# A change to a kernel

A Trainium2 kernel in Tile. Each change is traced through the code before it is run; then its result is given, and at the end why.

## The inputs

From the reference program:

~~~python
D_MODEL = 1024
BATCH = 1
SEQ = 512
DEPTH = 2
GRID_W = 64
CTX_LEN = 256
N_MIXERS = 2
BLK = 128
WINDOW = 128
ROPE_BASE = 10000.0
EPS = 1e-6
NEG_INF = -1e30
A_HEADS = 16
A_KV_HEADS = 4
A_GROUP = A_HEADS // A_KV_HEADS
A_HEAD_DIM = 64
A_WIDTH = A_HEADS * A_HEAD_DIM
A_KV_WIDTH = A_KV_HEADS * A_HEAD_DIM
A_IN = A_WIDTH + 2 * A_KV_WIDTH + A_WIDTH
B_HEADS = 16
B_NOPE = 64
B_ROPE = 32
B_V = 64
B_Q_RANK = 256
B_KV_RANK = 128
B_WIDTH = B_HEADS * B_V
B_IN = B_Q_RANK + B_KV_RANK + B_ROPE + B_WIDTH
CHUNK = 64
HEAD_DIM = 64
ROPE_THETA = 10000.0
A_Q_HEADS = (D_MODEL // 2) // HEAD_DIM
A_KV_HEADS_2 = A_Q_HEADS // 4
A_WINDOW = 128
A_PREV_CHUNKS = A_WINDOW // CHUNK
B_KEY_DIM = 128
B_VAL_DIM = 128
B_HEADS_2 = (D_MODEL // 2) // B_VAL_DIM
B_BLOCK = 32
C_HEADS = D_MODEL // HEAD_DIM
C_PREV_CHUNKS = 8
REL_CLIP = 128
D_FF = 2816
CONV_WIDTH = 3
A_Q_DIM = A_Q_HEADS * HEAD_DIM
A_KV_DIM = A_KV_HEADS_2 * HEAD_DIM
B_QK_DIM = B_HEADS_2 * B_KEY_DIM
ODD_IN = 3 * C_DIM
def setup_inputs(seed=0):
    out = dict(first_inputs(seed))
    for name, value in second_inputs(seed + 1).items():
        if name != "x":
            out[name + "_2"] = value
    return out
def setup_inputs(seed=0):
    import zlib
    import numpy as np
    out = dict(_drawn_inputs(seed))
    spreads = {}
    factors = {'norm_g_0': 4.621,
     'a_sinks_0': 8.0,
     'norm_g_1': 7.003,
     'b_q_norm_1': 8.0,
     'b_kv_norm_1': 4.59,
     'even_sinks_2': 8.0,
     'hgrn_norm_w_2': 3.477,
     'ffn_conv_b_2': 3.54}
    for name, (base, spread) in spreads.items():
        noise = np.random.default_rng([zlib.crc32(name.encode()), seed]).standard_normal(out[name].shape)
        drawn = base * np.exp(spread * noise) if base else spread * noise
        out[name] = __import__('jax').numpy.asarray(drawn.astype(out[name].dtype))
    for name, factor in factors.items():
        out[name] = (out[name] * factor).astype(out[name].dtype)
    return out
~~~

## The kernel

This version passes the check below. Parts that the changes do not touch are left out, as marked.

~~~python
from contextlib import ExitStack
import numpy as np
import concourse.bass as bass
import concourse.tile as tile
from concourse import mybir
F32 = mybir.dt.float32
F32R = mybir.dt.float32r
BF16 = mybir.dt.bfloat16
I32 = mybir.dt.int32
AF = mybir.ActivationFunctionType
ALU = mybir.AluOpType
AX = mybir.AxisListType
PSUM = bass.MemoryType.PSUM
P = 128
D = 1024
S = 512
# ... lines 17 to 36 left out
def _nat(w, ksub, cols):
# ... lines 38 to 40 left out
    for c in range(0, n, cols):
        for k in range(0, kc, ksub):
            out.append(np.ascontiguousarray(w3[k:k + ksub, :, c:c + cols].transpose(1, 0, 2)).reshape(P, -1))
# ... lines 44 to 99 left out
def _layout(x):
# ... lines 101 to 124 left out
    for g in range(4):
        hs = range(4 * g, 4 * g + 4)
        gq.append(np.concatenate([qh(h)[64:] for h in hs])[_halves(32, 4, True)])
        gq.append(np.concatenate([qh(4 * g)[:64], qh(4 * g + 1)[:64]]))
        gq.append(np.concatenate([qh(4 * g + 2)[:64], qh(4 * g + 3)[:64]]))
# ... lines 130 to 145 left out
    a["e_o"] = _nat(f("even_w_out_2")[0], 2, 512)
# ... lines 147 to 154 left out
    for l in (0, 1):
        w = f("ffn_w_up_2")[l]
        gr = []
        for m in range(NF):
            gr.append(np.arange(P * m, P * m + P))
            gr.append(2816 + np.arange(P * m, P * m + P))
        a[f"up{l}"] = _tiles(w, gr)
        a[f"dn{l}"] = _nat(f("ffn_w_down_2")[l], 2, 512)
        a[f"nw{l}"] = f("norm_w_2")[l]
# ... lines 164 to 166 left out
    for l in (0, 1):
        cp.append(np.concatenate([_cols(cw[l, j]) for j in range(3)], 1))
# ... lines 169 to 190 left out
def skew(gs, lag=2):
    late = []
    for g in gs:
        next(g)
        late.append(g)
# ... lines 196 to 201 left out
def mix(*gs):
    gs = [g for g in gs if g is not None]
    live = list(gs)
    while live:
        for g in list(live):
# ... lines 207 to 216 left out
class Prog:
    def __init__(self, tc, I, out, dbg=None, stop=None):
        self.tc, self.nc, self.I, self.out = tc, tc.nc, I, out
# ... lines 220 to 225 left out
        if self._dbg is not None and name in self._dbg:
            self.nc.sync.dma_start(self._dbg[name], ap)
    def t(self, pool, shape, dt, tag, bufs=None):
        return pool.tile(shape, dt, name=self.nm(tag), tag=tag, bufs=bufs)
# ... lines 230 to 233 left out
    def wchunk(self, src, n=1024, ext=None):
# ... lines 235 to 237 left out
        raw = self.t(rp, [P, 1024], F32, "raw", rb)
        nc.sync.dma_start(raw[:, :n], src)
        H = self.t(hp, [P, 1024], F32R, "wH", hb)
        L = self.t(hp, [P, 1024], F32R, "wL", hb)
        self.act(H[:, :n], raw[:, :n])
        nc.vector.tensor_sub(L[:, :n], raw[:, :n], H[:, :n].bitcast(F32))
        return H, L
    def bcast(self, ap, pool, n, tag, bufs=1):
# ... lines 246 to 248 left out
    def gemm_T(self, W, toks, off=0, kc=8):
        H, L = W
        for k in range(kc):
            st = slice(off + k * P, off + (k + 1) * P)
            for j, (w, hl) in enumerate(((H, 0), (H, 1), (L, 0))):
# ... lines 254 to 256 left out
    def gemm_first(self, srcs, pss, X, ahead=50):
        Ws = [self.wchunk(s_) for s_ in srcs]
        for hf in range(2):
            Xh = [[x[:, hf * C:hf * C + C] for x in X[i]] for i in range(2)]
            with self.tc.high_priority(ahead if hf == 0 else 0):
                for W, ps in zip(Ws, pss):
                    run(self.gemm_T(W, [(Xh, C, ps[:, hf * C:hf * C + C])]))
# ... lines 264 to 278 left out
    def norm_T(self, x, X, b, ps, acol, bcol=None, ss=None):
# ... lines 280 to 290 left out
        def turn():
            for g in range(2):
# ... lines 293 to 295 left out
                tps.append(tp)
        def evac():
            bs = slice(b * P, (b + 1) * P)
            if bcol is None:
                for g in range(2):
                    self.split(X[2][g][:, :, bs], X[3][g][:, :, bs], tps[g])
                return
            for g in range(2):
# ... lines 304 to 310 left out
                self.split(X[2][g][:, :, bs], X[3][g][:, :, bs], v)
        self.turns.append((turn, evac))
    def turn(self, n=0):
        while len(self.turns) > n:
            t, e = self.turns.pop(0)
            t()
            self.pending.append(e)
    def flush(self, all=True):
# ... lines 319 to 331 left out
    def out_proj(self, W, nch, X, nblk, ps, consume, first=None, late=0, begun=None):
        for g in range(2):
            tail = min(4, nch) if g else 0
            pst = [None] * nblk
            if begun and g == 0:
                pst[:len(begun)] = begun
            def emit(b, i, HL):
                if pst[b] is None:
                    pst[b] = self.bank("mm")
                elif begun and g == 0 and b < len(begun) and i < nch - 1:
                    return
                self.oproj_chunk(pst[b], X, b, i, HL, nch)
            def done(b):
                if b == 0 and first:
                    first(g)
                consume(g, b, pst[b])
            for i in range(nch - tail):
                HL = self.wchunk(W[g * nch + i])
# ... lines 350 to 353 left out
            HLs = [self.wchunk(W[g * nch + i], ext=self.np_ if i == nch - 1 else None) for i in range(nch - tail, nch)]
# ... lines 355 to 370 left out
    def ada_stat(self, th, ps):
# ... lines 372 to 377 left out
        for j in range(2):
            H, L = st[:, :, 3 + 64 * j], st[:, :, 35 + 64 * j]
            self.act(H, v[:, j])
            nc.vector.tensor_sub(L, v[:, j], H.bitcast(F32))
        self.adast = st
    def ada_chunk(self, l, c, pm, row=0):
        for i in range(4):
            HL = self.wchunk(self.I[f"ada{l}"][c * 4 + i])
# ... lines 386 to 427 left out
    def ada_gates(self, l, c, ps, gates):
# ... lines 429 to 431 left out
        for j, gt in enumerate(gates):
# ... lines 433 to 458 left out
    def split(self, H, L, src, scale=None):
        if scale is None:
            self.act(H, src)
            self.nc.vector.tensor_sub(L, src, H.bitcast(F32))
        else:
            self.act(H, src, scale=scale)
            self.nc.vector.scalar_tensor_tensor(L, src, scale, H.bitcast(F32), op0=ALU.mult, op1=ALU.subtract)
# ... lines 466 to 501 left out
            nc.vector.tensor_add(xs[b][:, sl], xs[b][:, sl], t)
            self.sq(xs[b], ss[b], g)
            if g == 1:
                after(b, ss[b])
        return consume
    def res_norm(self, xs, nw, pool, after, norm=True):
        nc = self.nc
        hold = {}
        def consume(g, b, ps):
            sl = slice(g * 512, g * 512 + 512)
            if g == 0:
                hold[b] = [self.t(self.sm, [P, 2], F32, "ss2", 8)]
            ss = hold[b][0]
            y = self.t(pool, [P, 512], F32, "y", 5)
            self.act(self.junk(), ps, AF.Square, scale=1.0 / 32.0, accum_out=ss[:, g:g + 1])
            nc.vector.tensor_mul(y, ps, nw[:, sl])
            hold[b].append(y)
            if g == 1:
                nc.vector.tensor_scalar(ss[:, 0:1], ss[:, 0:1], ss[:, 1:2], EPS, op0=ALU.add, op1=ALU.add)
                r = self.rstd(ss[:, 0:1])
                s2 = self.t(self.sm, [P, 2], F32, "ss2", 8) if norm else None
                for f in range(2):
                    s_ = slice(f * 512, f * 512 + 512)
                    nc.vector.scalar_tensor_tensor(xs[b][:, s_], hold[b][1 + f], r, xs[b][:, s_],
                                                   op0=ALU.mult, op1=ALU.add)
                    if norm:
                        self.sq(xs[b], s2, f)
                after(b, s2)
        return consume
# ... lines 531 to 540 stand in the diff
                self.split(h[:, :C], l[:, :C], OC[k])
            self.split(h[:, n - S:], l[:, n - S:], OT[k])
            H.append(h)
            L.append(l)
        return H, L
    def newX(self, pool=None, n=S, tag="X"):
        H, L = ([self.t(pool or self.gp, [P, 4, n], F32R, f"{tag}{z}{g}", 1) for g in range(2)] for z in "HL")
        return [H[k // 4][:, k % 4, :] for k in range(8)], [L[k // 4][:, k % 4, :] for k in range(8)], H, L
    def newO(self):
        return [self.t(self.op, [P, S], F32, f"OT{k}", 1) for k in range(8)]
    def oslot(self, k, dt=F32R):
        return self.t(self.op, [P, C], dt, f"OC{k}", 1)
    def pool(self, es, name, side="left"):
        return es.enter_context(self.tc.tile_pool(name=name, bufs=1, reuse_waits="tile", side=side))
    def psum(self, es, name, pb):
        self.ps = es.enter_context(self.tc.tile_pool(name=name, bufs=2, space=PSUM, reuse_waits="tile"))
        self.pb, self.mmn = pb, 0
    def bank(self, kind, shape=(P, 512)):
        if kind == "mm":
            kind = ("pj", "S", "pj", "S", "S", "po")[self.mmn % 6]
            self.mmn += 1
        return self.t(self.ps, list(shape), F32, kind, self.pb[kind])
    def block1(self):
        nc, tc, I = self.nc, self.tc, self.I
        with ExitStack() as ea:
            self.ag = self.pool(ea, "ada1")
# ... lines 567 to 573 stand in the diff
            newXc = lambda: self.newX(xc, C, "xc")
            X, Xc = self.newX(), newXc()
            ea = ExitStack()
            self.ap = self.pool(ea, "ada0", "right")
            with ExitStack() as e2:
                tmp, ps = self.pool(e2, "A0"), None
                self.np_ = tmp
                th = self.ada_prep()
                self.ada_stat(th, ps)
                ab = self.ada_ab(0)
                self.rp = (tmp, 8)
                mm = "mm"
                xT = self.t(tmp, [P, 8, 768], F32, "xT", 1)
                def modulate(ks):
                    for k in ks:
                        for (j, sl, Z) in ((1, slice(0, C), Xc), (0, slice(C, C + S), X)):
                            x, a, b = xT[:, k, sl], ab[0][:, j, k:k + 1], ab[1][:, j, k:k + 1]
                            if j:
                                nc.gpsimd.tensor_scalar(x, x, a, b, op0=ALU.mult, op1=ALU.add)
                                self.act(Z[0][k], x)
                                nc.gpsimd.tensor_tensor(Z[1][k], x, Z[0][k].bitcast(F32), op=ALU.subtract)
                            else:
                                nc.vector.tensor_scalar(x, x, a, b, op0=ALU.mult, op1=ALU.add)
                                self.split(Z[0][k], Z[1][k], x)
                ga = [self.ada_cols(0, h, ps, mm, tmp) for h in range(2)]
                next(ga[0])
                xs = []
                for b in range(6):
                    xt = self.t(tmp, [P, D], F32, "x0", 6)
                    nc.sync.dma_start(xt, I["ctx"][b * P:(b + 1) * P] if b < 2 else I["x"][(b - 2) * P:(b - 1) * P])
                    xs.append(xt)
# ... lines 605 to 621 left out
            OT, OC = self.newO(), [self.oslot(k, F32) for k in range(8)]
            with ExitStack() as e2:
                self.attn_a(X, Xc, OT, OC, self.pool(e2, "A1"), None)
            if self.stop == "A1":
                for t in range(8):
                    self.dbg(f"OT{t}", OT[t])
                    self.dbg(f"OC{t}", OC[t])
                return
            ea.close()
            ex = ExitStack()
            xp = self.pool(ex, "x1", "right")
            self.x = [self.t(xp, [P, D], F32, f"x{b}", 1) for b in range(4)]
            xd = [self.t(self.dp, [P, D], F32, f"xd{b}", 1) for b in range(4)]
            ps = None
            with ExitStack() as e2:
                tmp = self.pool(e2, "A2")
                self.np_ = tmp
                OX = self.split_o(OT, tmp, OC)
                ct = [self.t(tmp, [P, D], F32, f"c{b}", 1) for b in range(2)]
                xs = ct + self.x
                for b in range(6):
                    nc.sync.dma_start(xs[b], I["ctx"][b * P:(b + 1) * P] if b < 2 else I["x"][(b - 2) * P:(b - 1) * P])
                go = self.newO()
                gates = [go[0:2], go[2:4]]
                a, b_ = self.ab
                X, Xc = self.newX(), newXc()
                def after(b, ss):
                    if b < 2:
                        self.norm_T(xs[b], Xc, b, ps, a[:, 1], b_[:, 1], ss)
                    else:
                        nc.sync.dma_start(xd[b - 2], xs[b])
                        self.norm_T(xs[b], X, b - 2, ps, a[:, 0], b_[:, 0], ss)
                self.out_proj(I["a_o"], 4, OX, 6, ps, self.res_gate(xs, lambda b: gates[int(b < 2)], tmp, after),
                              lambda c: self.ada_gates(0, c, ps, gates), 1)
            if self.stop == "A2":
                for b in range(6):
                    self.dbg(f"x{b}", xs[b] if b >= 2 else xs[2])
# ... lines 659 to 665 stand in the diff
                return
        self.psum(self.glob, "Gb", BANKS)
        with ExitStack() as e2:
            self.xp = self.pool(self.glob, "x", "right")
            self.x = [self.t(self.xp, [P, D], F32, f"x{b}", 1) for b in range(4)]
            for b in range(4):
# ... lines 672 to 680 stand in the diff
            def after(b, ss):
                r = self.row_r(self.x[b], ss)
                nc.vector.scalar_tensor_tensor(self.x[b], self.x[b], r, fg, op0=ALU.mult, op1=ALU.mult)
# ... lines 684 to 689 stand in the diff
    def attn_a(self, X, Xc, OT, OC, pool, ps):
        nc, I = self.nc, self.I
        rope = self.t(pool, [P, 2 * S], F32, "rope", 1)
        nc.sync.dma_start(rope, I["rope_a"])
        rot = self.t(pool, [P, P], F32, "rot", 1)
        nc.sync.dma_start(rot, I["rot_a"])
        mask = self.t(pool, [P, 9 * P], BF16, "mask", 1)
        nc.sync.dma_start(mask, I["mask_a"])
        sink = self.bcast(I["a_sink"], pool, 16, "sink")
        nsink = self.t(pool, [P, 16], F32, "nsink", 1)
        nc.vector.tensor_scalar(nsink, sink, -1.0, None, op0=ALU.mult)
        V = [self.t(pool, [P, 4, P], F32R, f"V{b}", 1) for b in range(6)]
        K, Q, sg = {}, {}, {}
        def toks():
            px = self.bank("pj")
            pc = self.bank("pj")
            return px, pc, [(X, S, px), (Xc, C, pc[:, :C])]
        def g_v():
            HL = [self.wchunk(I["a_v"][i]) for i in range(2)]
            for b in range(6):
                src, bb = (Xc, b) if b < 2 else (X, b - 2)
                pm = self.bank("pj")
                for k in range(8):
                    for j, (hl, w) in enumerate(((0, 0), (0, 1), (1, 0))):
                        self.mm(pm[:, :256], src[hl][k][:, bb * P:(bb + 1) * P],
                                HL[k // 4][w][:, (k % 4) * 256:(k % 4) * 256 + 256],
                                start=(k == 0 and j == 0), stop=(k == 7 and j == 2))
                    yield
                pv = pm[:, :256].rearrange("p (h d) -> p h d", h=4)
                self.split(V[b][:, :, 0:64], V[b][:, :, 64:128], pv)
        def g_k(pr):
            W = self.wchunk(I["a_k"][pr])
            px, pc, tk = toks()
            yield from self.gemm_T(W, tk)
# ... lines 724 to 726 left out
            self.split(kH[:, :C], kL[:, :C], pc[:, :C])
            self.split(kH[:, C:], kL[:, C:], kf)
# ... lines 729 to 735 left out
        def g_q(t):
            W = self.wchunk(I["a_q"][t])
            px, pc, tk = toks()
            yield from self.gemm_T(W, tk)
# ... lines 740 to 742 left out
            self.split(qH[:, :C], qL[:, :C], pc[:, :C], -0.125)
            self.split(qH[:, C:], qL[:, C:], qf, -0.125)
# ... lines 745 to 750 left out
        def g_g(t):
            W = self.wchunk(I["a_g"][t])
            px, pc, tk = toks()
            yield from self.gemm_T(W, tk)
# ... lines 755 to 759 left out
        def gate(t):
            for o, g in zip((OT[t], OC[t]), sg[t]):
                nc.vector.scalar_tensor_tensor(o, o, 0.5, g, op0=ALU.mult, op1=ALU.mult)
        def head(n):
# ... lines 764 to 766 left out
            return self.head_a(Q[n], K[kv], V, kv, h, OT[t], OC[t], 64 * e, sink, nsink, mask, pool, ps)
# ... lines 768 to 770 left out
        pj = "pj"
# ... lines 772 to 774 left out
        for n in range(16):
# ... lines 776 to 780 left out
            if n % 2 == 1 and t > 0:
                fill.append(g_g(t - 1 if n < 15 else 7))
            if n == 14:
                fill.append(g_g(6))
            if n == 5:
                fill.append(g_k(1))
            if n in (1, 2, 3, 4, 6, 8, 10):
                fill.append(some(bg, 5))
# ... lines 789 to 794 left out
    def small_soft(self, nm, l, sinkcol, n):
        nc = self.nc
        if sinkcol is not None:
            es = self.t(self.sm, [P, 4], F32, "es", 3)
            self.act(es[:, :n], nm[:, :n], AF.Exp, bias=sinkcol)
            nc.vector.tensor_add(l[:, :n], l[:, :n], es[:, :n])
# ... lines 801 to 808 left out
    def pt_pair(self, pool, tag, bufs):
        return (self.t(pool, [P, 512], F32R, tag + "H", bufs), self.t(pool, [P, 512], F32R, tag + "L", bufs))
    def head_a(self, Q, K, V, kv, h, OT, OC, p0, sink, nsink, mask, pool, ps):
# ... lines 812 to 814 left out
        def scores(n):
# ... lines 816 to 834 left out
            for i in range(4):
# ... lines 836 to 874 left out
                st["P"].append((Pt, n_))
                yield
        def ctx():
# ... lines 878 to 881 left out
                    nc.tensor.transpose(tp[:, (2 * j + i) * P:(2 * j + i + 1) * P],
                                        Pt[:, (2 * i + j) * P:(2 * i + j + 1) * P], self.ident)
            PT = self.pt_pair(pool, "PT", 4)
            self.split(PT[0], PT[1], tp)
            yield
            po = self.bank("po")
            for n in range(2):
                self.pv(po, slice(0, C), V[n][:, kv, :], *(z[:, n * C:n * C + C] for z in PT), n, 1)
            self.o_sum(po, C, OC[p0:p0 + 64], pool)
        def part(kb):
            Ps = st["P"]
            if kb < 2:
                qs, at = range(4), lambda i: kb
            else:
                b = kb - 2
                qs, at = range(max(0, b - 1), min(3, b + 1) + 1), lambda i: 2 + b - max(0, i - 1)
            tp = self.bank("tp")
            i0, nn = qs[0], len(qs) * P
            for i in qs:
                nc.tensor.transpose(tp[:, (i - i0) * P:(i - i0 + 1) * P],
                                    Ps[i][0][:, at(i) * P:(at(i) + 1) * P], self.ident)
            PT = self.pt_pair(pool, "PT", 4)
            self.split(PT[0][:, :nn], PT[1][:, :nn], tp[:, :nn])
            yield
            if kb == 0:
                st["po"] = self.bank("po")
            po = st["po"]
            self.pv(po, slice(i0 * P, i0 * P + nn), V[kb][:, kv, :], *(z[:, :nn] for z in PT), kb, 5)
# ... lines 910 to 916 stand in the diff
        kvH, kvL = self.t(bp, [P, S], F32R, "kvH", 1), self.t(bp, [P, S], F32R, "kvL", 1)
        kcH, kcL = self.oslot(0), self.oslot(1)
        kr = [[self.oslot(2 + 3 * i + j) for j in range(3)] for i in range(2)]
        bq, bkv = self.colv("bq"), self.colv("bkv")
        with ExitStack() as es:
            tmp, ps = self.pool(es, "B0"), None
            tab = self.t(tmp, [P, 4, 2, 32], F32, "tabkr", 1)
            nc.sync.dma_start(tab.rearrange("p b s d -> p (b s d)"), I["rope_kr"])
            HLs = [self.wchunk(I["b_c"][i], 832, tmp if i == 3 else None) for i in range(4)]
            for b in range(6):
                src, bb, o = (Xc, b, 256) if b < 2 else (X, b - 2, 0)
                pm = self.bank("mm")
                for k in range(8):
                    for j, (hl, w) in enumerate(((0, 0), (0, 1), (1, 0))):
                        self.mm(pm[:, o:416], src[hl][k][:, bb * P:(bb + 1) * P],
                                HLs[k // 2][w][:, (k % 2) * 416 + o:(k % 2) * 416 + 416],
                                start=(k == 0 and j == 0), stop=(k == 7 and j == 2))
                xh = self.t(tmp, [P, 416], F32, "xhc", 2)
                ms = self.t(self.sm, [P, 2], F32, "ss2", 8)
                self.act(xh[:, 256:384], pm[:, 256:384], AF.Square, accum_out=ms[:, 1:2])
                nc.vector.tensor_scalar(ms[:, 1:2], ms[:, 1:2], 1.0 / 128.0, EPS, op0=ALU.mult, op1=ALU.add)
                if b >= 2:
                    self.act(xh[:, 0:256], pm[:, 0:256], AF.Square, scale=1.0 / 16.0, accum_out=ms[:, 0:1])
                    nc.vector.tensor_scalar(ms[:, 0:1], ms[:, 0:1], EPS, None, op0=ALU.add)
                    r = self.rstd(ms, 2)
                    nc.vector.tensor_scalar(xh[:, 0:256], pm[:, 0:256], r[:, 0:1], None, op0=ALU.mult)
                    r = r[:, 1:2]
                    rot = self.t(self.sm, [P, 32], F32, "krr", 2)
                    for z in (0, 16):
                        nc.vector.tensor_mul(rot[:, z:z + 16], pm[:, 400 - z:416 - z], tab[:, bb, 1, z:z + 16])
                    nc.vector.tensor_mul(xh[:, 384:416], pm[:, 384:416], tab[:, bb, 0])
                    nc.vector.tensor_add(xh[:, 384:416], xh[:, 384:416], rot)
                else:
                    r = self.rstd(ms[:, 1:2])
                    nc.vector.tensor_copy(xh[:, 384:416], pm[:, 384:416])
                nc.vector.tensor_scalar(xh[:, 256:384], pm[:, 256:384], r, None, op0=ALU.mult)
                tp = self.bank("tp", [P, 4, P])
                for k in range(0 if b >= 2 else 2, 3):
                    nc.tensor.transpose(tp[:, k, :], xh[:, k * P:(k + 1) * P], self.ident)
                nc.tensor.transpose(tp[0:32, 3, :], xh[:, 384:416], self.ident)
                if b >= 2:
                    for k in range(2):
                        self.split(cqH[k][:, bb * P:(bb + 1) * P], cqL[k][:, bb * P:(bb + 1) * P], tp[:, k, :], bq[:, k:k + 1])
                sl = slice(bb * P, (bb + 1) * P)
                if b < 2:
                    self.split(kcH[:, sl], kcL[:, sl], tp[:, 2, :], bkv)
                else:
                    self.split(kvH[:, sl], kvL[:, sl], tp[:, 2, :], bkv)
                sl = slice(b % 2 * P, (b % 2 + 1) * P)
# ... lines 966 to 971 stand in the diff
            sc = -float(96.0 ** -0.5)
            Q, K, V = {}, {}, {}
            st = {"pj": "mm"}
            def pjt():
                return self.bank(st["pj"])
            def pair(k, t):
                if t:
                    return self.xslot(k)
                return [self.t(pool, [P, 768], F32R, "P", 7) for _ in range(2)]
            def g_g(t):
                W = self.wchunk(I["b_g"][t])
                pg = pjt()
                yield from self.gemm_T(W, [(X, S, pg)])
                self.act(OT[t], pg, AF.Tanh, scale=0.5)
                nc.vector.scalar_tensor_tensor(OT[t], OT[t], 1.0, pg, op0=ALU.add, op1=ALU.mult)
            cq = (cqH, cqL)
            kvx = ([kvH], [kvL])
            kvc = ([kcH], [kcL])
            def g_qk(t):
                g, e = t // 2, t % 2
                if e == 0:
                    V["q"] = self.wchunk(I["b_uq"][g], 768)
                    pj = pjt()
                    yield from self.gemm_T(V["q"], [(cq, S, pj)], 0, 2)
                    qr = self.rope(pj, pool, rope)
                    V["r"] = pair(4, t)
                    self.split(*(z[:, :S] for z in V["r"]), qr, sc)
                    yield
# ... lines 1000 to 1003 left out
                self.split(*(z[:, :S] for z in tq), pj, sc)
# ... lines 1005 to 1016 left out
                self.split(*(z[:, :S] for z in xk), px)
                pc = pjt()
                yield from self.gemm_T(WK, [(kvc, C, pc[:, :C])], 128 * t, 1)
                self.split(ck[0][:, :C], ck[1][:, :C], pc[:, :C])
# ... lines 1021 to 1027 left out
                yield
            def g_v(g):
                if g == 0:
                    V["w"] = self.wchunk(I["b_uv"], ext=pool)
                H, L = V["w"]
                V[g] = []
                for b in range(6):
                    pv = pjt()
                    lH, lL, bb = (kcH, kcL, b) if b < 2 else (kvH, kvL, b - 2)
                    for n, (l, w) in enumerate(((lH, H), (lH, L), (lL, H))):
                        self.mm(pv[:, :256], l[:, bb * P:(bb + 1) * P], w[:, g * 256:(g + 1) * 256], start=n == 0, stop=n == 2)
                    vb = self.t(pool, [P, 4, P], F32R, "V", 8)
                    p3 = pv[:, :256].rearrange("p (h d) -> p h d", h=4)
                    self.split(vb[:, :, 0:64], vb[:, :, 64:128], p3)
                    V[g].append(vb)
                    yield
            for t in range(4):
                run(g_g(t))
            merge(chain(g_g(4), g_g(5)), g_v(0), None)
            WK = self.wchunk(I["b_uk"])
            merge(chain(g_g(6), g_g(7)), g_qk(0), None)
            self.xs = self.newX()
            st["pj"] = "pj"
            es_ps.close()
            self.psum(es, "B3p", {"pj": 1, "tp": 2, "po": 1, "S2": 2})
            s2 = None
            for h in range(16):
                s1, nxt = self.head_b(Q[h], K[h], V, h, OT[h // 2], pool, ps)
                fill = [g_qk(h // 2 + 1)] if h % 2 == 0 and h < 14 else []
# ... lines 1057 to 1064 stand in the diff
        p0 = 64 * (h % 2)
        def scores():
            st["nm"] = nm = self.t(self.sm, [P, 4], F32, "nm", 6)
            st["l"] = l = self.t(self.sm, [P, 4], F32, "l", 6)
            for i in range(4):
                Sp = self.bank("S2", [P, 2, 512])
                qs = slice(i * P, (i + 1) * P)
                for f in range(2):
                    ks = slice(f * 384, f * 384 + 384)
                    for n, (a, b) in enumerate(((0, 0), (0, 1), (1, 0))):
                        self.mm(Sp[:, f, :384], Q[a][0:96, qs], K[b][0:96, ks], start=n == 0, stop=n == 2)
                nc.vector.tensor_reduce(nm[:, i:i + 1], Sp[:, :, :384], axis=AX.XY, op=ALU.min)
                Pt = self.t(pool, [P, 768], F32, "P", 7)
                self.act(Pt.rearrange("p (f k) -> p f k", f=2), Sp[:, :, :384], AF.Exp, scale=-1.0,
                         bias=nm[:, i:i + 1], accum_out=l[:, i:i + 1])
                st["P"].append(Pt)
                yield
            nc.vector.reciprocal(l, l)
        def part(kb):
            Ps = st["P"]
            tp = self.bank("tp")
            for i in range(4):
                nc.tensor.transpose(tp[:, i * P:(i + 1) * P], Ps[i][:, kb * P:(kb + 1) * P], self.ident)
            PT = self.pt_x()
            self.split(PT[0], PT[1], tp)
            yield
            if kb == 0:
                st["po"] = self.bank("po")
            po = st["po"]
            self.pv(po, slice(0, S), V[h // 4][kb][:, h % 4, :], *PT, kb, 5)
            if kb == 4:
                bc = self.rows(st["l"], 4, ps)
                nc.vector.scalar_tensor_tensor(OT[p0:p0 + 64], bc[0:64], 0.5, OT[p0:p0 + 64], op0=ALU.mult, op1=ALU.mult)
            if kb < 5:
                return
            t = self.t(pool, [P, 512], F32, "tmp", 3)
            self.act(t[0:64], po[64:128])
            o = self.t(pool, [P, 512], F32, "tmp", 3)
# ... lines 1103 to 1113 stand in the diff
            self.out_proj(W, 4, OX, 4, ps,
                          self.res_norm(self.x, nwt, tmp, lambda b, ss: self.norm_T(self.x[b], X, b, ps, gn, None, ss)), begun=begun)
    def ffn(self, l, pre):
        nc, I = self.nc, self.I
        X = self.X
        cw, cb = self.colv(f"cw{l}"), self.colv(f"cb{l}")
        with ExitStack() as es:
            tmp, ps = self.pool(es, f"F{l}"), None
            self.np_ = tmp
            HH, HL = [], []
            oc = [self.t(self.op, [P, S], F32R, f"OT{k}", 1) for k in range(8)]
            up = [self.bank("mm") for _ in range(3)]
            self.gemm_first([I[f"up{l}"][i] for i in range(3)], up, X)
            for m in range(NF):
                for i in (2 * m, 2 * m + 1):
                    if i > 2:
                        up.append(self.bank("mm"))
                        run(self.gemm_T(self.wchunk(I[f"up{l}"][i]), [(X, S, up[i])]))
                pu, pv = up[2 * m:2 * m + 2]
                w = lambda j: cw[:, j * NF + m:j * NF + m + 1]
                c = self.t(tmp, [P, S], F32, "y", 5)
                self.act(c, pu, scale=w(2), bias=cb[:, m:m + 1])
                nc.vector.scalar_tensor_tensor(c[:, 1:], pu[:, :S - 1], w(1), c[:, 1:], op0=ALU.mult, op1=ALU.add)
                nc.vector.scalar_tensor_tensor(c[:, 2:], pu[:, :S - 2], w(0), c[:, 2:], op0=ALU.mult, op1=ALU.add)
                self.act(c, c, AF.Gelu)
                nc.vector.tensor_mul(c, c, pv)
                if m < 4:
                    h, lo = oc[2 * m], oc[2 * m + 1]
                else:
                    h = self.t(tmp, [P, S], F32R, f"hH{m}", 1)
                    lo = (self.oslot(2 * m - 8), self.oslot(2 * m - 7)) if m < 8 else self.t(tmp, [P, S], F32R, f"hL{m}", 1)
                self.act(h, c)
                if isinstance(lo, tuple):
                    for z in range(2):
                        zs = slice(z * C, (z + 1) * C)
                        nc.vector.tensor_sub(lo[z], c[:, zs], h[:, zs].bitcast(F32))
                else:
                    nc.vector.tensor_sub(lo, c, h.bitcast(F32))
                HH.append(h)
                HL.append(lo)
            nwt = self.bcast(I[f"nw{l}"][3], tmp, D, "nw")
            if pre is None:
                def after(b, ss):
                    nc.sync.dma_start(self.out[b * P:(b + 1) * P], self.x[b])
            else:
                self.X = Xn = self.newX()
                gn = self.bcast(pre, tmp, D, "gn")
                def after(b, ss):
                    self.norm_T(self.x[b], Xn, b, ps, gn, None, ss)
            self.out_proj(I[f"dn{l}"], 11, (HH, HL), 4, ps, self.res_norm(self.x, nwt, tmp, after, pre is not None))
    def even(self):
# ... lines 1165 to 1171 stand in the diff
            mask, mh = ld("mask_e", [P, 2 * P]), ld("mask_h", [P, P], I32)
            sink = self.bcast(I["e_sink"], pool, 8, "sink")
            nsink = self.t(pool, [P, 8], F32, "nsink", 1)
            nc.vector.tensor_scalar(nsink, sink, -1.0, None, op0=ALU.mult)
            lb = self.t(pool, [P, 3, 4], F32, "lb", 1)
            nc.vector.tensor_sub(lb[:, 0], self.colv("lb0"), self.colv("lb1"))
            self.act(lb[:, 0], lb[:, 0], AF.Tanh, scale=0.5)
            nc.vector.tensor_scalar(lb[:, 0], lb[:, 0], 0.5, 0.5, op0=ALU.mult, op1=ALU.add)
            nc.vector.tensor_scalar(lb[:, 2], lb[:, 0], -0.5, 0.5, op0=ALU.mult, op1=ALU.add)
            nc.vector.tensor_add(lb[:, 1], lb[:, 0], lb[:, 2])
            cum = [self.t(pool, [P, 16, 48], F32, f"cum{i}", 1) for i in range(2)]
            for c in cum:
                nc.gpsimd.memset(c[:, :, 0:16], 0.0)
            sT = self.t(pool, [P, 4, P], F32, "sT", 1)
            nc.gpsimd.memset(sT, 0.0)
            K, Q, V, F, I_ = [], {}, [], {}, []
            st = {"pj": "mm"}
            def pjt():
                return self.bank(st["pj"])
            def proj(W):
                pj = pjt()
                yield from self.gemm_T(self.wchunk(W), [(X, S, pj)])
                return pj
            def g_k():
                pj = yield from proj(I["e_ka"][0])
                kf = self.rope(pj, pool, rope)
                tH, tL = self.t(pool, [P, S], F32R, "tH", 1), self.t(pool, [P, S], F32R, "tL", 1)
                self.split(tH, tL, kf)
                for e in range(2):
# ... lines 1201 to 1204 left out
                    K.append(k2)
                yield
            def g_v():
# ... lines 1208 to 1213 left out
                for b in range(4):
                    v = self.t(pool, [P, 2, P], F32R, f"V{b}", 1)
                    self.split(v[:, :, 0:64], v[:, :, 64:128],
                               tp[:, b * P:(b + 1) * P].rearrange("p (h d) -> p h d", h=2))
                    V.append(v)
                yield
            def g_q(t):
# ... lines 1221 to 1223 left out
                self.split(tH, tL, qf, -0.125)
# ... lines 1225 to 1248 left out
            def g_i():
                HLs = [self.wchunk(I["e_ib"][i], ext=pool if i == 3 else None) for i in range(4)]
                for b in range(4):
# ... lines 1252 to 1259 left out
                    I_.append(it)
# ... lines 1261 to 1316 left out
                        n = 4 * c + j
                        if n > 0:
                            self.mm(po[32 * j:32 * j + 32, c], q[:, n * 32:n * 32 + 32], st(n - 1),
                                    start=False, stop=j == 3, skip_group_check=True)
                    yield
                r4 = self.t(self.sm, [P, 4], F32, "r4", 2)
                on = self.t(pool, [P, 4, P], F32, "tmp", 3)
                for c in range(4):
                    self.act(on[:, c], po[:, c], AF.Square, accum_out=r4[:, c:c + 1])
                nc.vector.tensor_scalar(r4, r4, 1.0 / 128.0, EPS, op0=ALU.mult, op1=ALU.add)
                r4 = self.rstd(r4, 4)
                for c in range(4):
                    nc.vector.tensor_scalar(on[:, c], po[:, c], r4[:, c:c + 1], None, op0=ALU.mult)
                for _ in range(2):
                    yield
                tp = self.bank("tp")
                for c in range(4):
                    nc.tensor.transpose(tp[:, c * P:(c + 1) * P], on[:, c], self.ident)
                gn = self.colv("gn")
                self.act(OT[4 + h], tp, scale=gn[:, h:h + 1])
                yield
            def g_g(h):
                pg = yield from proj(I["e_gb"][h])
                self.silu_gate(pg, S, OT[4 + h], pool)
                yield
            pf = [pjt() for _ in range(3)]
            self.gemm_first([I["e_fb"][h] for h in range(3)], pf, X)
            for h in range(4):
                run(g_f(h, pf[h] if h < 3 else None))
# ... lines 1346 to 1358 stand in the diff
        st = {"P": []}
        def scores():
            st["nm"] = nm = self.t(self.sm, [P, 4], F32, "nm", 6)
            st["l"] = l = self.t(self.sm, [P, 4], F32, "l", 6)
            for i in range(4):
                lo = max(0, i - 1)
                n = (i + 1 - lo) * P
                Sp = self.bank("S")
                for w in range(2):
                    self.mm(Sp[:, :n], Q[:, i * P:(i + 1) * P], K[:, w, lo * P:lo * P + n], start=w == 0, stop=w == 1)
                Pt = self.oslot((4 * h + i) % 8, F32)
                nc.vector.tensor_tensor_reduce(out=Pt[:, :n], in0=Sp[:, :n], in1=mask[:, 2 * P - n:], scale=1.0, scalar=ns,
                                               op0=ALU.add, op1=ALU.min, accum_out=nm[:, i:i + 1])
                self.act(Pt[:, :n], Pt[:, :n], AF.Exp, scale=-1.0, bias=nm[:, i:i + 1], accum_out=l[:, i:i + 1])
                st["P"].append((Pt, n))
                if i == 3:
                    st["r"] = self.small_soft(nm, l, sc, 4)
                yield
        def values():
            Ps = st["P"]
            po = self.bank("po")
            for g in range(2):
                tp = self.bank("tp")
                z = 0
                at = []
                for kb in (2 * g, 2 * g + 1):
                    qs = [i for i in (kb, kb + 1) if i < 4]
                    at.append((kb, z, len(qs) * P))
# ... lines 1387 to 1391 left out
                self.split(PT[0][:, :z], PT[1][:, :z], tp[:, :z])
# ... lines 1393 to 1397 left out
    def odd(self):
        nc, I = self.nc, self.I
        X = self.X
        OT = self.newO()
        eo = ExitStack()
        op = self.pool(eo, "OX")
        OX = [self.t(op, [P, S], F32R, f"oH{k}", 1) for k in range(8)], []
        def split_o(k):
            pl, tag = (self.op, f"OT{k - 1}") if k else (op, "oL0")
            OX[1].append(self.t(pl, [P, S], F32R, tag, 1))
            self.split(OX[0][k], OX[1][k], OT[k])
        with ExitStack() as es:
            pool, ps = self.pool(es, "O"), None
            Q, K, V = {}, {}, {}
# ... lines 1412 to 1414 left out
            def proj(W):
                pj = pjt()
                yield from self.gemm_T(self.wchunk(W), [(X, S, pj)])
                return pj
            def g_qk(t):
                for nme, dst, dup in (("o_q", Q, False), ("o_k", K, True)):
                    pj = yield from proj(I[nme][t])
                    tH, tL = self.t(pool, [P, S], F32R, "tH", 1), self.t(pool, [P, S], F32R, "tL", 1)
                    self.split(tH, tL, pj, None if dup else 0.125)
# ... lines 1424 to 1436 left out
            def g_v(g):
                HL = [self.wchunk(I["o_v"][2 * g + i]) for i in range(2)]
                V[g] = []
                for b in range(4):
# ... lines 1441 to 1449 left out
                    self.split(vb[:, :, 0:64], vb[:, :, 64:128], p3)
                    V[g].append(vb)
# ... lines 1452 to 1458 left out
            def g_out():
                for i in range(3):
                    HL = self.wchunk(I["o_o"][i])
                    for b in range(4):
                        if i == 0:
                            begun.append(self.bank("pj" if b < 2 else "S"))
                        self.oproj_chunk(begun[b], OX, b, i, HL, 4)
                        yield
            begun = []
            pre = g_out()
# ... lines 1469 to 1473 left out
            for h in range(16):
                s1, nxt = head(h)
                fill = [g_qk(h // 2 + 1)] if h % 2 == 0 and h < 14 else []
                if h % 4 == 1 and h < 12:
                    fill.append(g_v(h // 4 + 1))
                if h == 15:
                    fill.append(some(pre, 3))
                merge(s1, s2, chain(*fill))
                if h % 2 == 0 and h:
                    split_o(h // 2 - 1)
                s2 = nxt
            merge(s2, pre)
            split_o(7)
# ... lines 1487 to 1490 left out
        self.mixer_end(OT, I["o_o"], I["nw1"][1], I["nw1"][2], "O2", OX, begun)
        eo.close()
    def head_o(self, Q, K, V, h, OT, p0, R, pool, ps):
        nc = self.nc
        st = {"P": []}
        def scores():
            st["m"] = m = self.t(self.sm, [P, 4], F32, "nm", 6)
            st["l"] = l = self.t(self.sm, [P, 4], F32, "l", 6)
            for i in range(4):
# ... lines 1500 to 1512 left out
                st["P"].append((Pt, n))
                yield
        def part(kb):
# ... lines 1516 to 1521 left out
            self.split(PT[0][:, :n], PT[1][:, :n], tp[:, :n])
# ... lines 1523 to 1539 left out
    def build(self):
        nc, tc, I = self.nc, self.tc, self.I
        with ExitStack() as glob:
# ... lines 1543 to 1546 left out
            self.gp = glob.enter_context(tc.tile_pool(name="X", bufs=1))
            self.sm = glob.enter_context(tc.tile_pool(name="small", bufs=1))
            self.op = self.pool(glob, "OT", "right")
# ... lines 1550 to 1566 left out
            if self.stop != "E2":
                self.ffn(0, self.I["nw1"][0])
            if self.stop in ("E2", "F0"):
# ... lines 1570 to 1577 left out
def kernel(**inputs):
# ... lines 1579 to 1582 left out
    I = {k: nc.dram_tensor("in_" + k, v.shape, mybir.dt.from_np(v.dtype), kind="ExternalInput").ap()
# ... lines 1584 to 1589 left out
~~~

## The check

Each version is built for the chip and then run in the instruction-level simulator with its race detector on. The run must end, and the outputs must be finite and agree with the reference within bounds. A version can fail by a data race, a semaphore race, a deadlock, NaN or inf, wrong values, a read of memory that it has not written, or a refusal by the build. The simulator fills memory that was never written with NaN and refuses most reads of bytes that still belong to an earlier tile. Tile gives a tile its slot at its first write; tiles of one tag take their slots in the order in which the code first writes them, while other ready work may be reordered; a deadlock over slots is found when the kernel is built.

## Change 1, to the kernel above

~~~diff
--- before.py
+++ after.py
@@ -531,10 +531,17 @@
     def colv(self, n):
         o, w = COLS[n]
         return self.cols[:, o:o + w]
-    def split_o(self, OT, pool, OC=None):
+    def split_two(self, OT, pool):
+        H = [self.t(pool, [P, S], F32R, f"eH{k}", 1) for k in range(2)]
+        L = []
+        for k in range(2):
+            L.append(self.t(self.op, [P, S], F32R, "OT0", 1) if k else self.t(pool, [P, S], F32R, "eL", 1))
+            self.split(H[k], L[k], OT[k])
+        return H, L
+    def split_o(self, OT, pool, OC=None, first=((), ())):
         n = S if OC is None else C + S
-        H, L = [], []
-        for k in range(8):
+        H, L = list(first[0]), list(first[1])
+        for k in range(len(H), 8):
             h = self.t(pool, [P, n], F32R, f"oH{k}", 1)
             l = self.t(pool, [P, n], F32R, f"oL{k}", 1)
             if OC is not None:
@@ -567,7 +574,7 @@
             self.block1_()
     def block1_(self):
         nc, tc, I = self.nc, self.tc, self.I
-        eg = ExitStack()
+        eg, bx = ExitStack(), ExitStack()
         self.psum(eg, "Ga", BANKS)
         with ExitStack() as eb, ExitStack() as es:
             xc = self.pool(es, "Xc")
@@ -659,7 +666,7 @@
                 return
             ex.close()
             OT = self.newO()
-            self.attn_b(X, Xc, OT, self.pool(eb, "B1", "right"), es, eg)
+            first = self.attn_b(X, Xc, OT, self.pool(eb, "B1", "right"), es, eg, bx)
             if self.stop == "B1":
                 for t in range(8):
                     self.dbg(f"OT{t}", OT[t])
@@ -672,9 +679,9 @@
                 nc.sync.dma_start(self.x[b], xd[b])
             tmp, ps = self.pool(e2, "B2"), None
             self.np_ = tmp
-            OX = self.split_o(OT, tmp)
+            OX = self.split_o(OT, tmp, None, first)
             go = self.newO()
-            gates = [go[0:2]]
+            gates = [go[1:3]]
             fg = self.bcast(I["fg"][0], tmp, D, "fg")
             gn = self.bcast(I["nw0"][0], tmp, D, "gn")
             self.X = X = self.newX()
@@ -684,6 +691,7 @@
                 self.norm_T(self.x[b], X, b, ps, gn)
             self.out_proj(I["b_o"], 4, OX, 4, ps, self.res_gate(self.x, lambda b: gates[0], tmp, after),
                           lambda c: self.ada_gates(1, c, ps, gates))
+        bx.close()
         if self.stop == "B2":
             for b in range(4):
                 self.dbg(f"x{b}", self.x[b])
@@ -910,7 +918,7 @@
             if kb == 5:
                 self.o_sum(po, S, OT[p0:p0 + 64], pool)
         return scores(0), skew([ctx()] + [part(kb) for kb in range(6)])
-    def attn_b(self, X, Xc, OT, bp, es_xc, es_ps):
+    def attn_b(self, X, Xc, OT, bp, es_xc, es_ps, bx):
         nc, I = self.nc, self.I
         cqH = [self.t(bp, [P, S], F32R, f"cqH{k}", 1) for k in range(2)]
         cqL = [self.t(bp, [P, S], F32R, f"cqL{k}", 1) for k in range(2)]
@@ -966,6 +974,7 @@
                 self.split(kr[0][b // 2][0:32, sl], kr[1][b // 2][0:32, sl], tp[0:32, 3, :])
         es_xc.close()
         with ExitStack() as es:
+            ex = self.pool(bx, "BX")
             pool, ps = self.pool(es, "B3"), None
             rope = self.t(pool, [P, 2 * S], F32, "rope", 1)
             nc.sync.dma_start(rope, I["rope_b"])
@@ -1057,8 +1066,11 @@
                 if h % 4 == 2 and h < 14:
                     fill.append(g_v(h // 4 + 1))
                 merge(s1, s2, chain(*fill))
+                if h == 8:
+                    first = self.split_two(OT, ex)
                 s2 = nxt
             merge(s2)
+        return first
     def head_b(self, Q, K, V, h, OT, pool, ps):
         nc = self.nc
         st = {"P": []}
@@ -1103,11 +1115,11 @@
             nc.vector.tensor_add(o[p0:p0 + 64], po[0:64], t[0:64])
             nc.vector.tensor_mul(OT[p0:p0 + 64], o[p0:p0 + 64], OT[p0:p0 + 64])
         return scores(), skew((part(kb) for kb in range(6)), 3)
-    def mixer_end(self, OT, W, nw, pre, tag, OX=None, begun=None):
+    def mixer_end(self, OT, W, nw, pre, tag, OX=None, begun=None, first=((), ())):
         with ExitStack() as es:
             tmp, ps = self.pool(es, tag), None
             self.np_ = tmp
-            OX = OX or self.split_o(OT, tmp)
+            OX = OX or self.split_o(OT, tmp, None, first)
             nwt = self.bcast(nw, tmp, D, "nw")
             self.X = X = self.newX()
             gn = self.bcast(pre, tmp, D, "gn")
@@ -1165,7 +1177,9 @@
         nc, I = self.nc, self.I
         X = self.X
         OT = self.newO()
+        eo = ExitStack()
         with ExitStack() as es:
+            ex = self.pool(eo, "EX")
             pool, ps = self.pool(es, "E"), None
             ld = lambda n, shape, dt=F32: self.load(pool, n, shape, dt)
             rope = ld("rope_e", [P, 2 * S])
@@ -1346,13 +1360,15 @@
             run(g_i())
             st["pj"] = "pj"
             merge(chain(*[g_h(h) for h in range(4)]), g_attn(), None)
+            first = self.split_two(OT, ex)
             for h in range(4):
                 run(g_g(h))
         if self.stop == "E1":
             for t in range(8):
                 self.dbg(f"OT{t}", OT[t])
             return
-        self.mixer_end(OT, I["e_o"], I["nw0"][1], I["nw0"][2], "E2")
+        self.mixer_end(OT, I["e_o"], I["nw0"][1], I["nw0"][2], "E2", first=first)
+        eo.close()
     def head_e(self, Q, K, V, kv, h, OT, p0, sink, nsink, mask, pool, ps):
         nc = self.nc
         sc, ns = sink[:, h:h + 1], nsink[:, h:h + 1]
~~~

### Trace

1. The hunks, in order.
 - `split_two` is new. It makes `eH0`, `eH1` and `eL` in a passed pool, plus a second tile under tag `OT0` in `self.op`, each [128, 512] F32R, so 2048 bytes per partition.
 - `split_o` gains `first` and starts at `k = len(H)`.
 - `block1_` makes `bx`, passes it to `attn_b`, passes `first` to `split_o`, moves the gates from `go[0:2]` to `go[1:3]`, and closes `bx` after `B2`.
 - `attn_b` opens pool `BX` before `B3`, calls `split_two` after the merge at `h == 8`, and returns `first`.
 - `mixer_end` forwards `first`.
 - `even` opens `EX` before `E`, calls `split_two` before the `g_g` runs, and closes `eo` after `mixer_end`.
 - No PSUM bank or semaphore is named anywhere.

2. `split_two` by hand.
 - Trip k=0: `L[0]` is `eL`, and `self.split(H[0], L[0], OT[0])` does `self.act(H, src)`, then `tensor_sub(L, src, H.bitcast(F32))`. The ScalarE and VectorE operands are all SBUF, in the same form as the old `oH`/`oL` calls.
 - Trip k=1: the conditional takes `self.t(self.op, [P, S], F32R, "OT0", 1)`. `eH1` is written from `OT[1]`, then the `OT0` tile from `OT[1]` minus `eH1`.
 - The tag has one slot, so the first write of `L[1]` needs the old `OT[0]` released. The last listed reader of `OT[0]` is trip k=0, which is earlier in the code and does not depend on trip 1. No cycle forms here.
 - The dtype change under one tag has equal size: 512 × 4 = 2048 bytes both ways.

3. Are `OT[0]` and `OT[1]` final at `h == 8` in `attn_b`?
 - At trip 0, `s1` is the scores of head 0 and `s2` is None. At trip 1, `s2` is the value part of head 0. At trip 8, `merge(s1, s2, chain(*fill))` runs the scores of head 8 with the values of head 7.
 - `head_b` gets `OT[h // 2]`, so `OT[0]` belongs to heads 0 and 1 and `OT[1]` to heads 2 and 3. The last writes are in `part(5)`: `nc.vector.tensor_mul(OT[p0:p0 + 64], o[p0:p0 + 64], OT[p0:p0 + 64])`.
 - `head_b` takes both halves, p0 = 0 and 64. Head 3 ran as `s2` in trip 4.
 - `g_g(t)`, which writes the tanh gate into `OT[t]`, ran for t = 0 to 7 before the loop. Trips 9 to 15 touch `OT[4]` to `OT[7]`; the values of head 8 also go to `OT[4]`.
 - The body of `merge` is left out. Its other uses, such as `merge(chain(g_g(4), g_g(5)), g_v(0), None)` followed by use of `V[0]`, need it to exhaust its generators. Even with a lag there is a margin of four trips.

4. Who still uses the old `OT[0]` after its slot is taken?
 - `block1_` passes the list `OT` to `split_o` with `H, L = list(first[0]), list(first[1])`, and `range(len(H), 8)` gives k = 2 to 7. The `dbg` loop is behind `self.stop == "B1"`.
 - A stale read of `OT[0]` would need index 0, and no printed line uses it after the split. That suspicion closes at `range(len(H), 8)`.

5. Could `go = self.newO()` overwrite `L[1]`?
 - `newO` makes tiles under all eight tags, but a slot is given at first write. `gates = [go[1:3]]` names `go[1]` and `go[2]`, so `go[0]` is never written, just as `go[2]` to `go[7]` were never written before.
 - With the old `go[0:2]`, the first gate would have waited for `L[1]`, which `out_proj` still reads. The shift avoids that wait.
 - `go[1]` needs old `OT[1]` released, whose last reader is trip k=1 of `split_two`. `go[2]` needs `OT[2]` released, whose last reader is trip k=2 of `split_o`. Both precede `ada_gates` in the code.
 - `gates[0]` is still a list of two tiles, so the consumer gets the same shape.

6. Contents of `OX` for `B2`: `H` holds eH0, eH1, oH2 to oH7, and `L` holds eL, the OT0 tile, oL2 to oL7. That is eight each, all [128, 512] F32R with n = S.
 - `split_o` without `OC` takes `self.split(h[:, n - S:], ...)` with n - S = 0, so whole tiles are written. Every entry is written before the matmuls read it.
 - The `A2` call passes `OC` and the default `((), ())`, hence k = 0 to 7 unchanged.

7. Pool nesting for `BX`.
 - `es_xc.close()` runs first, then `ex = self.pool(bx, "BX")` on the left, then `B3` on the left in the inner `es`. The inner `es` closes `B3` at the return; `BX` stays.
 - `eb` closes `B1`, which is on the right. `B2` opens on the left above `BX` and closes with `e2`; then `bx.close()` runs at the outer indent. `ada1` was opened earlier in `block1` and closes later. The order is last in, first out.
 - `BX` may sit on bytes of `Xc` tiles. The pools use `reuse_waits="tile"`, and Tile orders the first writes behind the old accessors. The early `return` paths that skip the close are debugging stops only.

8. `EX` in `even`: `EX` opens before `E`; `E` closes with `es`; `E2` opens and closes in `mixer_end`; then `eo.close()`. This is nested correctly too.
 - `first` is assigned inside the `with` and used after it, but its tiles are in `EX` and `self.op`, not in `E`, so they outlive `E`.

9. Are `OT[0]` and `OT[1]` final in `even`?
 - The call follows `merge(chain(*[g_h(h) for h in range(4)]), g_attn(), None)`. `g_h` writes `OT[4 + h]` through `self.act(OT[4 + h], tp, scale=gn[:, h:h + 1])`, and the later `g_g` runs `self.silu_gate(pg, S, OT[4 + h], pool)`. Neither touches 0 or 1.
 - The body of `g_attn` is left out, but no printed step after this merge writes attention output, and `mixer_end` reads it next in the passing version. If attention writes came after, they would have to be in `g_g`, whose printed body excludes it.

10. Later holders of tag `OT0`. After `B2`, `even` makes a new `OT[0]`, whose first write waits for the `B2` projection to finish with `L[1]`. That projection does not wait on `even`.
 - After `E2`, `ffn` takes `oc[0]` under `OT0`, again after the projection in code order; `gemm_first` and the up projections need `X`, which the projection has produced by then. `odd` passes `OX`, so its `split_o` is not called. No wait runs backwards.

11. Space. `BX` and `EX` each add 3 × 2048 = 6144 bytes per partition while `B3` or `E` is open. In `B2` and `E2`, four tiles (8192 bytes) leave `tmp`, so the net there is minus 2048 bytes.
 - Much of the size of `E`, `B3` and the weight pools is in left-out lines, so the total cannot be formed. Placing one L tile in `OT0` saves 2048 bytes. A refusal for space stays possible but nothing printed shows it.

12. Weighing. The riskiest new access is the write of `L[1]` into the `OT0` slot while the rest of the mixer runs. `range(len(H), 8)` removes every later read of `OT[0]`, and `go[1:3]` keeps the gates off the slot. Lifetimes, order and pool nesting all close. The one open risk is the 6 KiB in `B3` and `E`. The forecast is that the version passes.

Verdict before the run: it passes the check (chance of passing: 82 in 100).

### Result

The version passed the check.

## Why change 1 passed

A near version deadlocked:

~~~text
DeadlockException: Deadlock detected!
Tile OT0_1951_8681 (needed by I-8809, InstTensorTensor from kernel.py::439) is waiting for a slot of tag 'OT0' of pool 'OT' (bufs=1); all of that tag's slots are held by OT0_1744_7619.
Tile raw_2085_9177 (needed by I-9178, InstDMACopy from kernel.py::239) is waiting for a slot of tag 'raw' of pool 'w' (bufs=2); all of that tag's slots are held by raw_2079_9165, raw_2082_9171.
Tile wH_2080_9167 (needed by I-9169, InstActivation from kernel.py::231) is waiting for a slot of tag 'wH' of pool 'w' (bufs=3); all of that tag's slots are held by wH_1997_8854, wH_2000_8860, wH_2003_8866.
[cut]
~~~

From that version to this one:

~~~diff
--- before.py
+++ after.py
@@ -682,5 +682,5 @@
             OX = self.split_o(OT, tmp, None, first)
             go = self.newO()
-            gates = [go[0:2]]
+            gates = [go[1:3]]
             fg = self.bcast(I["fg"][0], tmp, D, "fg")
             gn = self.bcast(I["nw0"][0], tmp, D, "gn")
~~~

The tightest place is tag `OT0` in `self.op`, which has bufs=1. `split_two` puts `L[1]` there, and `out_proj` reads it for every block in both halves, g = 0 and g = 1. Within a half, `done` calls `first(g)`, here `ada_gates`, and then `consume`, so the gates are written while the second half's reads of `L[1]` are still to come.

With `gates = [go[0:2]]`, `go[0]` is under tag `OT0`. Its first write needs the slot of `L[1]`, which is released only after the g = 1 matmuls. Those come after g = 0 work that needs the gate. The message fits: `OT0_1951_8681`, needed by the InstTensorTensor I-8809, waits for the slot held by `OT0_1744_7619`, and `raw` and `wH` wait behind. The message gives the tiles only by tag and number, and its rest is cut. But line 439 falls in the left-out lines 433 to 458, which begin in the gate loop of `ada_gates`, and the one line that differs takes only the gates off tag `OT0`, so the two are `go[0]` and `L[1]`.

`gates = [go[1:3]]` removes the cycle: `go[1]` and `go[2]` take slots whose last readers are the splits of `OT[1]` and `OT[2]`, both before the projection. In the kernel before change 1, `go[0:2]` was safe because `split_o` put every L tile in `tmp`, leaving the `OT0` slot free once `OT[0]` was split. The deciding rule, a slot at first write and one slot per tag, comes from the stated Tile behaviour and `bufs` of 1.

On a chip. No chip run of this version is shown, and a pass in the simulator leaves that open.

The trace in hindsight. The forecast was right. Step 5 decided it: it saw that `go[0]` would wait for `L[1]`, "which `out_proj` still reads", and that `go[1:3]` avoids that. It stopped at a wait and did not follow it round to the deadlock, though nothing it wrote there is untrue. Step 10's "its `split_o` is not called" holds only for the method that `mixer_end` calls: `odd` has a local `split_o(k)` that does run, and at k = 1 it takes tag `OT0` again, a later holder that the step does not list. Recounted: three tiles of 2048 bytes are 6144, four leaving `tmp` are 8192, net minus 2048; head 3's values run in trip 4, four trips before the split.

Step 9 rested on the left-out body of `g_attn`, step 3 partly on `merge`, and step 11 formed no space total. The pass settles that the kernel fits and that the values agree in the simulator.

To carry over. When a tile still to be read is moved into a one-slot tag, list every later tile of that tag and check whether any is first written before the last read of the moved tile, above all inside the very loop that does the reading.
